# A change to a kernel

A Trainium2 kernel in Tile for eight cores. Each change is traced through the code before it is run; then its result is given, and at the end why.

## The inputs

From the reference program:

~~~python
D_MODEL = 1024
BATCH = 1
SEQ = 2048
DEPTH = 1
W_A = D_MODEL // 2
CONV_A_WIDTH = 31
DIFF_HEAD_DIM = 64
N_DIFF_HEADS = 4
W_B = N_DIFF_HEADS * 2 * DIFF_HEAD_DIM
W_C = D_MODEL // 2
CONV_C_WIDTH = 3
N_BRANCH = 3
Q_BLOCK = 128
NORM_EPS = 1e-6
SUBLN_EPS = 1e-5
SPLIT_SIZES = (W_A, W_A, W_A,
               W_B, W_B, W_B, W_B,
               W_C, W_C, W_C, W_C,
               N_BRANCH * D_MODEL)
N_IN = sum(SPLIT_SIZES)
SPLIT_IDX = tuple(int(i) for i in np.cumsum(SPLIT_SIZES)[:-1])
kernel_name = "hybrid_conformer_diffattn_shortconv_gated"
_drawn_inputs = setup_float32
def setup_float32(seed: int = 0) -> dict:
    key = jax.random.key(0)
    ks = jax.random.split(key, 20)
    f32 = jnp.float32
    nrm = lambda k, shape, scale: jax.random.normal(k, shape, f32) * scale
    return {
        "x": jax.random.normal(ks[0], (BATCH, SEQ, D_MODEL), f32),
        "norm_g": 1.0 + nrm(ks[1], (DEPTH, D_MODEL), 0.05),
        "w_in": nrm(ks[2], (DEPTH, D_MODEL, N_IN), D_MODEL ** -0.5),
        "gate_b": nrm(ks[3], (DEPTH, N_BRANCH * D_MODEL), 0.02),
        "conv_a_w": nrm(ks[4], (DEPTH, CONV_A_WIDTH, W_A), CONV_A_WIDTH ** -0.5),
        "conv_a_b": nrm(ks[5], (DEPTH, W_A), 0.02),
        "ln_a_g": 1.0 + nrm(ks[6], (DEPTH, W_A), 0.05),
        "ln_a_b": nrm(ks[7], (DEPTH, W_A), 0.02),
        "w_a_out": nrm(ks[8], (DEPTH, W_A, D_MODEL), W_A ** -0.5),
        "lam_q1": nrm(ks[9], (DEPTH, DIFF_HEAD_DIM), 0.1),
        "lam_k1": nrm(ks[10], (DEPTH, DIFF_HEAD_DIM), 0.1),
        "lam_q2": nrm(ks[11], (DEPTH, DIFF_HEAD_DIM), 0.1),
        "lam_k2": nrm(ks[12], (DEPTH, DIFF_HEAD_DIM), 0.1),
        "subln_g": 1.0 + nrm(ks[13], (DEPTH, 2 * DIFF_HEAD_DIM), 0.05),
        "w_b_out": nrm(ks[14], (DEPTH, W_B, D_MODEL), W_B ** -0.5),
        "conv_c_w": nrm(ks[15], (DEPTH, CONV_C_WIDTH, W_C), CONV_C_WIDTH ** -0.5),
        "w_c_out": nrm(ks[16], (DEPTH, W_C, D_MODEL), W_C ** -0.5),
        "w_o": nrm(ks[17], (DEPTH, D_MODEL, D_MODEL), D_MODEL ** -0.5),
        "final_g": 1.0 + nrm(ks[18], (D_MODEL,), 0.05),
    }
def setup_float32(seed=0):
    import zlib
    import numpy as np
    out = dict(_drawn_inputs(seed))
    spreads = {}
    factors = {'gate_b': 8.0,
     'conv_a_b': 8.0,
     'ln_a_g': 5.205,
     'ln_a_b': 24.757,
     'lam_q1': 30.025,
     'lam_k1': 44.299,
     'lam_k2': 34.584,
     'subln_g': 4.714,
     'lam_q2': 8.0}
    for name, (base, spread) in spreads.items():
        noise = np.random.default_rng([zlib.crc32(name.encode()), seed]).standard_normal(out[name].shape)
        drawn = base * np.exp(spread * noise) if base else spread * noise
        out[name] = __import__('jax').numpy.asarray(drawn.astype(out[name].dtype))
    for name, factor in factors.items():
        out[name] = (out[name] * factor).astype(out[name].dtype)
    return out
def setup_inputs():
    return {k: jnp.asarray(v).astype(jnp.bfloat16) for k, v in setup_float32(0).items()}
~~~

## The kernel

This version passes the check below.

~~~python
from concourse import mybir
import concourse.bass as bass
from concourse.masks import make_identity
BF = mybir.dt.bfloat16
F32 = mybir.dt.float32
AX = mybir.AxisListType
AF = mybir.ActivationFunctionType
ALU = mybir.AluOpType
NEG = -1.0e30
G = [list(range(8))]
SHARD = ("core_a", "core_b", "hbm")
PE_ = mybir.EngineType.PE
ACT_ = mybir.EngineType.Activation
DVE_ = mybir.EngineType.DVE
DEPTH = 3
FILL = 41
def input_shard_spec():
    return {
        "x": (None, SHARD, None),
        "conv_a_w": (None, None, SHARD),
    }
def kernel(tc, ins, outs):
    nc = tc.nc
    with (
        tc.sbuf_pool(name="const", bufs=1) as cp,
        tc.sbuf_pool(name="wseg", bufs=7) as wp,
        tc.sbuf_pool(name="tmp", bufs=2) as tp,
        tc.sbuf_pool(name="tmpa", bufs=4) as ta,
        tc.sbuf_pool(name="pexp", bufs=4) as xp,
        tc.psum_pool(name="pmm", bufs=2) as pmm,
        tc.psum_pool(name="ps1", bufs=1) as ps1,
        tc.psum_pool(name="ps2", bufs=2) as ps2,
        tc.psum_pool(name="po", bufs=2) as pop,
        tc.sbuf_pool(name="shared", bufs=1) as sp,
        tc.sbuf_pool(name="evp", bufs=2) as ep,
    ):
        steps = body(tc, nc, ins, outs[0], cp, wp, tp, ta, xp, pmm, ps1, ps2, pop, sp, ep)
        with tc.manual_schedule(engines={PE_, DVE_, ACT_}):
            next(steps)
        with tc.manual_schedule(engines={PE_}):
            env = next(steps)
        with tc.manual_schedule(engines={PE_, DVE_, ACT_}):
            finish_t1(tc, env)
def body(tc, nc, ins, out, cp, wp, tp, ta, xp, pmm, ps1, ps2, pop, sp, ep):
    V, S, P, T = nc.vector, nc.scalar, nc.gpsimd, nc.tensor
    xt = cp.tile([128, 2, 1024], BF, name="xt")
    nc.sync.dma_start(out=xt[:, 0, :], in_=ins["x"][0, 0:128, :])
    ng = cp.tile([128, 8], BF, name="ng")
    nc.scalar.dma_start(out=ng[:], in_=ins["norm_g"].rearrange("o (p k) -> p (o k)", k=8))
    nc.sync.dma_start(out=xt[:, 1, :], in_=ins["x"][0, 128:256, :])
    loads = []
    def after(i, j):
        tc.add_manual_dep(i.ins, j.ins.name, mybir.DependencyInfo(mybir.DependencyClass.Sync, mybir.DependencyReason.DATA), reason="order")
    def load(o, i):
        ld = nc.sync.dma_start(out=o, in_=i).ins
        if len(loads) >= DEPTH:
            tc.add_manual_dep(ld, loads[-DEPTH].name, mybir.DependencyInfo(mybir.DependencyClass.Sync, mybir.DependencyReason.DATA), reason="bounded prefetch")
        loads.append(ld)
    def load_seg(s):
        w = wp.tile([128, 8, 512], BF, name="wseg")
        src = ins["w_in"][0, :, s * 512:(s + 1) * 512].rearrange("(p k) c -> p k c", k=8)
        for h in range(2):
            load(w[:, 4 * h:4 * h + 4], src[:, 4 * h:4 * h + 4])
        return w
    def load_out(n):
        w = wp.tile([128, 4, 1024], BF, name="wseg")
        pat = "(b p) d -> p b d" if n == "w_b_out" else "(p b) d -> p b d"
        src = ins[n][0].rearrange(pat, b=4)
        for h in range(2):
            load(w[:, 2 * h:2 * h + 2], src[:, 2 * h:2 * h + 2])
        return w
    segs = {}
    for s in (3, 4, 5, 1, 0):
        segs[s] = load_seg(s)
    mhalf = cp.tile([128, 1], F32, name="mhalf")
    P.memset(mhalf[:], -0.5)
    warm = cp.tile([128, 1], F32, name="warm")
    S.activation(warm[:], mhalf[:], AF.Exp)
    ident = cp.tile([128, 128], BF, name="ident")
    P.memset(ident[:], 0.0)
    identd = P.affine_select(out=ident[:], in_=ident[:], compare_op=ALU.not_equal, fill=1.0, base=0, pattern=[[-1, 128]], channel_multiplier=1)
    QT = cp.tile([65, 2048], BF, name="QT")
    KT = cp.tile([65, 2048], BF, name="KT")
    QT2 = cp.tile([128, 2048], BF, name="QT2")
    KT2 = cp.tile([128, 2048], BF, name="KT2")
    VV = cp.tile([128, 16, 129], BF, name="VV")
    wt = cp.tile([128, 512], BF, name="wt")
    V.memset(wt[:], 0.0)
    V.memset(VV[:, :, 128:129], 1.0)
    after(P.memset(KT[64:65, :], 1.0), identd)
    rx = cp.tile([128, 4, 260], BF, name="rx")
    V.memset(rx[:, :, 0:4], 0.0)
    hr = cp.tile([128, 9, 8], BF, name="hr")
    V.memset(hr[:, 0:1, :], 0.0)
    mcols = []
    for j in range(4):
        mc = cp.tile([128, 65], BF, name=f"mcol{j}")
        V.memset(mc[:], 0.0)
        mcols.append(mc)
    def rsq(o, i, pr=slice(0, 128)):
        n = i.shape[1]
        P.tensor_tensor(out=o[pr], in0=i[pr], in1=mhalf[pr].to_broadcast([pr.stop - pr.start, n]), op=ALU.pow)
    def keep_warm(n):
        wm = ps1.tile([128, 2, 512], F32, name="s1")
        for _ in range(n):
            T.matmul(wm[:, 0, :], ident[:], wt[:], start=True, stop=True)
    keep_warm(4)
    hT = cp.tile([128, 8, 256], BF, name="hT")
    hraw = sp.tile([128, 8, 256], BF, name="hraw", tag="shA")
    junk = sp.tile([128, 2, 1024], BF, name="junk", tag="shB")
    ss = cp.tile([128, 2], F32, name="ss")
    ng32 = cp.tile([128, 8], F32, name="ng32")
    V.tensor_copy(ng32[:], ng[:])
    id32 = cp.tile([128, 128], F32, name="id32")
    V.tensor_copy(id32[:], ident[:])
    S.activation(junk[:, 0, :], xt[:, 0, :], AF.Square, accum_out=ss[:, 0:1])
    pts = []
    for t in range(2):
        pt = pmm.tile([128, 8, 128], BF, name="mm")
        for k in range(8):
            T.transpose(pt[:, k, :], xt[:, t, k:1024:8], ident[:])
        pts.append(pt)
    keep_warm(3)
    for t, k in ((0, 0), (0, 4), (1, 0), (1, 4)):
        if (t, k) == (1, 0):
            for kk in range(4):
                S.activation(hraw[:, kk, 128:256], pts[1][:, kk, :], AF.Copy, scale=ng32[:, kk:kk + 1])
        else:
            V.tensor_tensor(out=hraw[:, k:k + 4, t * 128:(t + 1) * 128], in0=pts[t][:, k:k + 4, :], in1=ng[:, k:k + 4].unsqueeze(2).to_broadcast([128, 4, 128]), op=ALU.mult)
    S.activation(junk[:, 1, :], xt[:, 1, :], AF.Square, accum_out=ss[:, 1:2])
    rs = cp.tile([128, 2], F32, name="rs")
    V.tensor_scalar(out=rs[:], in0=ss[:], scalar1=1.0 / 1024, scalar2=1e-6, op0=ALU.mult, op1=ALU.add)
    rsq(rs, rs)
    rsb = []
    for t in range(2):
        rb = tp.tile([128, 128], F32, name="rb")
        P.tensor_copy(rb[:], rs[:, t:t + 1].to_broadcast([128, 128]))
        rsb.append(rb)
    pair = cp.tile([128, 2, 64], F32, name="pair")
    for n in range(2):
        P.tensor_tensor(out=pair[:, n, :], in0=id32[:, 0:64], in1=id32[:, 64:128], op=ALU.add)
    def proj(ps, w, cols, rhs=None):
        for k in range(8):
            T.matmul(ps, w[:, k, cols], hT[:, k, :] if rhs is None else hT[:, k, rhs], start=(k == 0), stop=(k == 7))
    def blk(b):
        return slice(b, 512, 4)
    qs = sp.tile([128, 4, 256], BF, name="qs", tag="shC")
    ks = sp.tile([128, 4, 256], BF, name="ks", tag="shD")
    vs = sp.tile([128, 2, 8, 128], BF, name="vs", tag="shB")
    rsp = ps1.tile([128, 2, 512], F32, name="s1")
    rsf = cp.tile([128, 256], F32, name="rsf")
    for s, dst in ((3, qs), (4, ks)):
        if s == 3:
            pss = [pmm.tile([128, 2, 256], F32, name="mm") for _ in range(2)]
        else:
            pss = [ps2.tile([128, 2, 256], F32, name="s2", tag="s2") for _ in range(2)]
        for kh in (0, 4):
            if s == 3 and kh == 4:
                for t in range(2):
                    T.matmul(rsp[:, 0, t * 128:(t + 1) * 128], rsb[t][:], id32[:], start=True, stop=True)
                S.copy(rsf[:], rsp[:, 0, 0:256])
            for b in range(4):
                for k in range(kh, kh + 4):
                    T.matmul(pss[b // 2][:, b % 2, :], segs[s][:, k, blk(b)], hraw[:, k, :], start=(k == 0 and b % 2 == 0), stop=(k == 7), skip_group_check=True)
        for b2 in range(2):
            V.tensor_tensor(out=dst[:, b2 * 2:b2 * 2 + 2, :], in0=pss[b2][:], in1=rsf[:].unsqueeze(1).to_broadcast([128, 2, 256]), op=ALU.mult)
        hh = slice(0, 4) if s == 3 else slice(4, 8)
        V.tensor_tensor(out=hT[:, hh, :], in0=hraw[:, hh, :], in1=rsf[:].unsqueeze(1).to_broadcast([128, 4, 256]), op=ALU.mult)
    for t in range(2):
        ps = pmm.tile([128, 512], F32, name="mm")
        for k in range(8):
            T.matmul(ps[:], hraw[:, k, t * 128:(t + 1) * 128], segs[5][:, k, :], start=(k == 0), stop=(k == 7))
        S.activation(vs[:, t, 0:8:2, :], ps[:].rearrange("p (h e) -> p h e", h=4), AF.Copy, scale=rs[:, t:t + 1])
        last_v = V.tensor_copy(vs[:, t, 1:8:2, :], vs[:, t, 0:8:2, :])
    with tc.collective(replica_groups=G, shared_outs=[QT[0:64, :], KT[0:64, :], QT2[64:128, :], KT2[64:128, :], VV[:, :, 0:128]], sems=5) as cc:
        i0 = cc.remote_dma_broadcast_einops(QT[0:64, :].rearrange("p (r t) -> p r t", r=8), qs[:], remote_sem=cc.sems[0], rearrange="R (S c) b t -> S (b c) R t", sizes={"c": 16})
        i3 = cc.remote_dma_broadcast_einops(QT2[64:128, :].rearrange("p (r t) -> p r t", r=8), qs[:], remote_sem=cc.sems[3], rearrange="R (S c) b t -> S (b c) R t", sizes={"c": 16})
        i1 = cc.remote_dma_broadcast_einops(KT[0:64, :].rearrange("p (r t) -> p r t", r=8), ks[:], remote_sem=cc.sems[1], rearrange="R (S c) b t -> S (b c) R t", sizes={"c": 16})
        i4 = cc.remote_dma_broadcast_einops(KT2[64:128, :].rearrange("p (r t) -> p r t", r=8), ks[:], remote_sem=cc.sems[4], rearrange="R (S c) b t -> S (b c) R t", sizes={"c": 16})
        i2 = cc.remote_dma_broadcast_einops(VV[:, :, 0:128], vs[:].rearrange("p t s e -> p t (s e)"), remote_sem=cc.sems[2], rearrange="R p t (S e) -> S p (R t) e")
        cc.wait_inc(cc.sems[0], i0, acquire=[QT[0:64, :]])
        cc.wait_inc(cc.sems[1], i1, acquire=[KT[0:64, :]])
        cc.wait_inc(cc.sems[3], i3, acquire=[QT2[64:128, :]])
        cc.wait_inc(cc.sems[4], i4, acquire=[KT2[64:128, :]])
        cc.wait_inc(cc.sems[2], i2, acquire=[VV[:, :, 0:128]])
    par = cp.tile([128, 48], F32, name="par")
    hgb = cp.tile([128, 24], F32, name="hgb")
    maskq = cp.tile([128, 128], BF, name="maskq")
    P.memset(maskq[:], 0.0)
    P.affine_select(out=maskq[:], in_=maskq[:], compare_op=ALU.is_ge, fill=NEG, base=0, pattern=[[-1, 128]], channel_multiplier=1)
    maskk = cp.tile([128, 128], BF, name="maskk")
    P.memset(maskk[:], 0.0)
    P.affine_select(out=maskk[:], in_=maskk[:], compare_op=ALU.is_ge, fill=NEG, base=0, pattern=[[1, 128]], channel_multiplier=-1)
    onesm = cp.tile([128, 128], BF, name="onesm")
    V.memset(onesm[:], 1.0 / 512.0)
    negid = cp.tile([128, 128], BF, name="negid")
    V.tensor_scalar(out=negid[:], in0=ident[:], scalar1=-1.0, scalar2=None, op0=ALU.mult)
    yield
    for s in (8, 9):
        segs[s] = load_seg(s)
    par16 = cp.tile([128, 48], BF, name="par16")
    lamv = cp.tile([128, 4, 64], BF, name="lamv")
    sg = cp.tile([128, 128], BF, name="sg")
    fg = cp.tile([128, 1024], BF, name="fg")
    nc.sync.dma_start(out=par16[:, 24:28], in_=ins["conv_a_b"].rearrange("o (p b) -> p (o b)", b=4))
    nc.sync.dma_start(out=par16[:, 28:32], in_=ins["ln_a_g"].rearrange("o (p b) -> p (o b)", b=4))
    nc.sync.dma_start(out=par16[:, 32:36], in_=ins["ln_a_b"].rearrange("o (p b) -> p (o b)", b=4))
    nc.sync.dma_start(out=par16[:, 36:48].rearrange("p (k b) -> p k b", b=4), in_=ins["conv_c_w"][0].rearrange("k (p b) -> p k b", b=4))
    nc.sync.dma_start(out=par16[:, 0:24].rearrange("p (i b) -> p i b", b=4), in_=ins["gate_b"][0].rearrange("(i p b) -> p i b", b=4, p=128))
    for j, n in enumerate(("lam_q1", "lam_k1", "lam_q2", "lam_k2")):
        nc.sync.dma_start(out=lamv[:, j, :], in_=ins[n][0, :].partition_broadcast(128))
    nc.sync.dma_start(out=sg[:], in_=ins["subln_g"][0, :].partition_broadcast(128))
    Wq = cp.tile([128, 40, 4], BF, name="Wq")
    P.memset(Wq[:], 0.0)
    for j in range(8):
        q0 = max(0, 9 - j)
        k0 = q0 + j - 9
        n = min(40 - q0, 31 - k0)
        nc.sync.dma_start(out=Wq[j * 16:(j + 1) * 16, q0:q0 + n, :], in_=ins["conv_a_w"][0, k0:k0 + n, :].rearrange("k (c b) -> c k b", b=4))
    pidv = nc.vector.partition_id()
    CB, LG, LB, CW = 24, 28, 32, 36
    u = sp.tile([128, 4, 8, 32], BF, name="u", tag="shE")
    for b in range(4):
        ps = pmm.tile([128, 2, 256], F32, name="mm")
        proj(ps[:, 0, :], segs[1], blk(b))
        proj(ps[:, 1, :], segs[0], blk(b))
        tg = ta.tile([128, 256], F32, name="tga", tag="tA")
        S.activation(tg[:], ps[:, 0, :], AF.Tanh, scale=0.5)
        last_u = V.scalar_tensor_tensor(out=u[:, b].rearrange("p j g -> p g j"), in0=tg[:].rearrange("p (g j) -> p g j", j=8), scalar=1.0, in1=ps[:, 1, :].rearrange("p (g j) -> p g j", j=8), op0=ALU.add, op1=ALU.mult)
    with tc.collective(replica_groups=G, shared_outs=[rx[:, b, 4:260] for b in range(4)], sems=4) as cc:
        for b in range(4):
            i0 = cc.remote_dma_broadcast_einops(rx[:, b, 4:260].rearrange("p (r g) -> p r g", r=8), u[:, b], remote_sem=cc.sems[b], rearrange="R (S c) j g -> S (j c) R g", sizes={"c": 16})
        for b in range(4):
            cc.wait_inc(cc.sems[b], i0, acquire=[rx[:, b, 4:260]])
    after(V.tensor_copy(par[:], par16[:]), last_u)
    V.tensor_scalar(out=hgb[:], in0=par[:, 0:24], scalar1=0.5, scalar2=None, op0=ALU.mult)
    E16 = cp.tile([128, 16], BF, name="E16")
    with nc.allow_low_precision("sum of a 0/1 row with a single 1"):
        V.tensor_reduce(out=E16[:], in_=ident[:].rearrange("p (j c) -> p c j", c=16), axis=AX.X, op=ALU.add)
    V.tensor_scalar(out=E16[:], in0=E16[:], scalar1=0.5, scalar2=None, op0=ALU.mult)
    Tm = cp.tile([128, 4, 5, 8, 16], BF, name="Tm")
    for b in range(4):
        for jp in range(8):
            P.tensor_tensor(out=Tm[:, b, :, jp, :], in0=E16[:].unsqueeze(1).to_broadcast([128, 5, 16]), in1=Wq[:, 7 - jp:40:8, b].unsqueeze(2).to_broadcast([128, 5, 16]), op=ALU.mult)
    pc = cp.tile([128, 4, 258], BF, name="pc")
    actc = cp.tile([128, 4, 256], BF, name="actc")
    hs = cp.tile([128, 4, 2], BF, name="hs")
    for s in (2, 11, 12, 7, 10):
        segs[s] = load_seg(s)
    fg2 = cp.tile([128, 512], BF, name="fg2")
    x2 = cp.tile([128, 2, 512], BF, name="x2")
    def load_late():
        nc.sync.dma_start(out=fg[:], in_=ins["final_g"][:].partition_broadcast(128))
        for n in range(2):
            nc.sync.dma_start(out=fg2[n * 64:(n + 1) * 64, :], in_=ins["final_g"][n * 512:(n + 1) * 512].partition_broadcast(64))
            nc.sync.dma_start(out=x2[n * 64:(n + 1) * 64], in_=ins["x"][0, 128:256, n * 512:(n + 1) * 512].rearrange("(g p) c -> p g c", g=2))
    scz = cp.tile([128, 4, 256], BF, name="scz")
    saz = cp.tile([128, 4, 8, 32], BF, name="saz")
    tgt = cp.tile([128, 24, 256], BF, name="tgt")
    ysend = cp.tile([128, 4, 8, 32], BF, name="ysend")
    yr = cp.tile([128, 4, 8, 32], BF, name="yr")
    yb = sp.tile([128, 4, 256], BF, name="yb", tag="shC")
    ycen = cp.tile([128, 4, 256], BF, name="ycen")
    ysq = sp.tile([128, 4, 256], BF, name="ysq", tag="shD")
    vln = cp.tile([128, 2], F32, name="vln")
    za = sp.tile([128, 4, 256], BF, name="za", tag="shE")
    tza = sp.tile([128, 4, 256], F32, name="tza", tag="shB")
    acta = cp.tile([128, 4, 256], BF, name="acta")
    mac = cp.tile([128, 8, 256], BF, name="mac")
    sg4 = cp.tile([128, 128], F32, name="sg4")
    gz = cp.tile([128, 2, 512], BF, name="gz")
    actbT = cp.tile([128, 4, 256], BF, name="actbT")
    mT = sp.tile([128, 8, 256], BF, name="mT", tag="shA")
    osend = cp.tile([128, 8, 128], BF, name="osend0")
    osend2 = [cp.tile([64, 8, 128], BF, name=f"osend2{t}") for t in range(2)]
    orec = [cp.tile([128, 8, 128], BF, name=f"orec{t}") for t in range(2)]
    nlam = cp.tile([128, 1], F32, name="nlam")
    tail = []
    def mm():
        if tail:
            tail.append(1)
            if len(tail) % 2:
                return ps2.tile([128, 512], F32, name="s2", tag="s2")
        return pmm.tile([128, 512], F32, name="mm", tag="mm")
    def gates(w, s):
        for b2 in range(2):
            ps = pmm.tile([128, 2, 256], F32, name="mm")
            for b in range(2):
                proj(ps[:, b, :], w, blk(b2 * 2 + b))
                if b == 0:
                    yield
            for b in range(2):
                d = s * 4 + b2 * 2 + b
                S.activation(tgt[:, d, :], ps[:, b, :], AF.Tanh, bias=hgb[:, d:d + 1], scale=0.5)
            yield
    def gates_t(w, s, t):
        tok = slice(t * 128, (t + 1) * 128)
        ps = mm()
        for b in range(4):
            proj(ps[:, b * 128:(b + 1) * 128], w, blk(b), tok)
            if b == 1:
                yield
        for b in range(4):
            d = s * 4 + b
            S.activation(tgt[:, d, tok], ps[:, b * 128:(b + 1) * 128], AF.Tanh, bias=hgb[:, d:d + 1], scale=0.5)
        yield
    def out_proj(n, act, g0):
        w = load_out(n)
        for d2 in range(4):
            ps = pmm.tile([128, 2, 256], F32, name="mm")
            for d in range(2):
                dd = d2 * 2 + d
                hf, b = dd // 4, dd % 4
                for k in range(4):
                    T.matmul(ps[:, d, :], w[:, k, hf * 512 + b:hf * 512 + 512:4], act[:, k, :], start=(k == 0), stop=(k == 3))
            gd = slice(g0 + d2 * 2, g0 + d2 * 2 + 2)
            md = mac[:, d2 * 2:d2 * 2 + 2, :]
            V.scalar_tensor_tensor(out=md, in0=tgt[:, gd, :], scalar=1.0, in1=ps[:], op0=ALU.add, op1=ALU.mult)
            yield
    def b_z(t):
        ps = mm()
        for k in range(8):
            T.matmul(ps[:], hT[:, k, t * 128:(t + 1) * 128], segs[6][:, k, :], start=(k == 0), stop=(k == 7))
            if k == 3:
                yield
        tb = ta.tile([128, 512], F32, name="tb", tag="tA")
        S.activation(tb[:], ps[:], AF.Tanh, scale=0.5)
        V.scalar_tensor_tensor(out=tb[:], in0=tb[:], scalar=1.0, in1=ps[:], op0=ALU.add, op1=ALU.mult)
        P.tensor_tensor(out=gz[:, t, :].rearrange("p (h e) -> p h e", h=4), in0=tb[:].rearrange("p (h e) -> p h e", h=4), in1=sg4[:].unsqueeze(1).to_broadcast([128, 4, 128]), op=ALU.mult)
        yield
    def a_out(t):
        w = segs["wa"]
        av_ = acta[:].rearrange("p b (j g) -> p b j g", g=32)[:, :, :, t * 16:(t + 1) * 16]
        for hf in range(2):
            ps = mm()
            for b in range(4):
                for k in range(4):
                    T.matmul(ps[:, b * 128:(b + 1) * 128].rearrange("p (j g) -> p j g", g=16), w[:, k, hf * 512 + b:hf * 512 + 512:4], av_[:, k], start=(k == 0), stop=(k == 3))
            mt = ta.tile([128, 4, 128], BF, name="mt", tag="tA")
            for b in range(4):
                V.scalar_tensor_tensor(out=mt[:, b].rearrange("p (g j) -> p j g", j=8), in0=tgt[:, hf * 4 + b, t * 128:(t + 1) * 128].rearrange("p (g j) -> p j g", j=8), scalar=1.0, in1=ps[:, b * 128:(b + 1) * 128].rearrange("p (j g) -> p j g", g=16), op0=ALU.add, op1=ALU.mult)
            md = mac[:, hf * 4:hf * 4 + 4, t * 128:(t + 1) * 128]
            V.tensor_tensor(out=md, in0=md, in1=mt[:], op=ALU.add)
            yield
    def b_out(wb, t0, n):
        tok = slice(t0, t0 + n)
        for hf in range(2):
            ps = mm()
            for b in range(4):
                for k in range(4):
                    T.matmul(ps[:, b * n:(b + 1) * n], wb[:, k, hf * 512 + b:hf * 512 + 512:4], actbT[:, k, tok], start=(k == 0), stop=(k == 3))
            mt = ta.tile([128, 4, n], BF, name="mt", tag="tA")
            V.scalar_tensor_tensor(out=mt[:], in0=tgt[:, 8 + hf * 4:12 + hf * 4, tok], scalar=1.0, in1=ps[:, 0:4 * n].rearrange("p (b t) -> p b t", b=4), op0=ALU.add, op1=ALU.mult)
            V.tensor_tensor(out=mT[:, hf * 4:hf * 4 + 4, tok], in0=mac[:, hf * 4:hf * 4 + 4, tok], in1=mt[:], op=ALU.add)
            yield
    def b_chain(t, pr=slice(0, 128)):
        ov = orec[t][pr].rearrange("p (h m) e -> p h m e", m=2)
        av = ta.tile([128, 4, 128], F32, name="av", tag="tA")
        V.scalar_tensor_tensor(out=av[pr], in0=ov[:, :, 1, :], scalar=nlam[pr], in1=ov[:, :, 0, :], op0=ALU.mult, op1=ALU.add)
        sq = ta.tile([128, 4, 128], F32, name="sq", tag="tA")
        V.tensor_scalar(out=sq[pr], in0=av[pr], scalar1=2.0 ** 65, scalar2=-(2.0 ** 65), op0=ALU.min, op1=ALU.max)
        S.activation(sq[pr], sq[pr], AF.Square, scale=2.0 ** -40)
        yield
        sr = tp.tile([128, 4], F32, name="sr")
        V.tensor_reduce(out=sr[pr], in_=sq[pr], axis=AX.X, op=ALU.add)
        sv = tp.tile([128, 4], F32, name="sv")
        V.tensor_scalar(out=sv[pr], in0=sr[pr], scalar1=1.0 / 128, scalar2=1e-5 * 2.0 ** -80, op0=ALU.mult, op1=ALU.add)
        rsq(sv, sv, pr)
        fin_ok = tp.tile([128, 4], F32, name="finok")
        V.tensor_scalar(out=fin_ok[pr], in0=sr[pr], scalar1=2.0 ** 48, scalar2=2.0 ** -40, op0=ALU.is_lt, op1=ALU.mult)
        yield
        V.tensor_tensor(out=sv[pr], in0=sv[pr], in1=fin_ok[pr], op=ALU.mult)
        ab = tp.tile([128, 4, 128], BF, name="ab")
        for h in range(4):
            V.scalar_tensor_tensor(out=ab[pr, h, :], in0=av[pr, h, :], scalar=sv[pr, h:h + 1], in1=gz[pr, t, h * 128:(h + 1) * 128], op0=ALU.mult, op1=ALU.mult)
        return ab
    def b_transpose(ab, t0, pr=slice(0, 128)):
        n = pr.stop - pr.start
        pt = pmm.tile([128, 1024], BF, name="mm", tag="mm")
        for h in range(4):
            T.transpose(pt[:, h * n:(h + 1) * n], ab[pr, h, :], ident[pr, pr])
        S.copy(actbT[:, :, t0:t0 + n], pt[:, 0:4 * n].rearrange("p (h t) -> p h t", h=4))
    def w_o(wo, t):
        tok = slice(t * 128, (t + 1) * 128)
        y = cp.tile([128, 1024], F32, name="y")
        fs = tp.tile([128, 2], F32, name="fs")
        fin = cp.tile([128, 1024], BF, name=f"fin{t}")
        pss = [mm(), mm()]
        for kh in (0, 4):
            for n in range(2):
                for k in range(kh, kh + 4):
                    T.matmul(pss[n][:], mT[:, k, tok], wo[n][:, k // 4, k % 4, :], start=(k == 0), stop=(k == 7))
                if kh == 4:
                    yn = y[:, n * 512:(n + 1) * 512]
                    V.scalar_tensor_tensor(out=yn, in0=pss[n][:], scalar=0.5, in1=xt[:, t, n * 512:(n + 1) * 512], op0=ALU.mult, op1=ALU.add)
                    S.activation(fin[:, n * 512:(n + 1) * 512], yn, AF.Square, accum_out=fs[:, n:n + 1])
                    if n == 0:
                        P.tensor_tensor(out=yn, in0=yn, in1=fg[:, 0:512], op=ALU.mult)
                yield
        fr = tp.tile([128, 1], F32, name="fr")
        V.tensor_tensor(out=fr[:], in0=fs[:, 0:1], in1=fs[:, 1:2], op=ALU.add)
        V.tensor_scalar(out=fr[:], in0=fr[:], scalar1=1.0 / 1024, scalar2=1e-6, op0=ALU.mult, op1=ALU.add)
        rsq(fr, fr)
        V.tensor_scalar(out=fin[:, 0:512], in0=y[:, 0:512], scalar1=fr[:], scalar2=None, op0=ALU.mult)
        V.scalar_tensor_tensor(out=fin[:, 512:1024], in0=y[:, 512:1024], scalar=fr[:], in1=fg[:, 512:1024], op0=ALU.mult, op1=ALU.mult)
        evs = [ep.tile([128, 8, 512], BF, name="ev") for n in range(2)]
        with tc.collective(replica_groups=G, shared_outs=[e[:] for e in evs], sems=2) as cc:
            for n in range(2):
                i0 = cc.remote_dma_broadcast_einops(evs[n][:], fin[:, n * 512:(n + 1) * 512], remote_sem=cc.sems[n], repeat="R p f -> S p R f")
            for n in range(2):
                cc.wait_inc(cc.sems[n], i0, acquire=[evs[n][:]])
        for n in range(2):
            nc.sync.dma_start(out=out[0].rearrange("(r t p) d -> p r t d", t=2, p=128)[:, :, t, n * 512:(n + 1) * 512], in_=evs[n][:])
    evB = []
    def w_o64(wo, g):
        tok = slice(128 + 64 * g, 192 + 64 * g)
        ps = mm()
        for k in range(8):
            for n in range(2):
                T.matmul(ps[n * 64:(n + 1) * 64, :], mT[:, k, tok], wo[n][:, k // 4, k % 4, :], start=(k == 0), stop=(k == 7), skip_group_check=True)
        yield
        y = ta.tile([128, 512], F32, name="y2", tag="tA")
        fs = tp.tile([128, 1], F32, name="fs2")
        fin = cp.tile([128, 512], BF, name=f"fin2{g}")
        V.scalar_tensor_tensor(out=y[:], in0=ps[:], scalar=0.5, in1=x2[:, g, :], op0=ALU.mult, op1=ALU.add)
        S.activation(fin[:], y[:], AF.Square, accum_out=fs[:])
        yield
        pq = mm()
        T.matmul(pq[:, 0:1], pair[:].rearrange("p n t -> p (n t)"), fs[:], start=True, stop=True)
        fr = tp.tile([128, 1], F32, name="fr")
        V.tensor_scalar(out=fr[:], in0=pq[:, 0:1], scalar1=1.0 / 1024, scalar2=1e-6, op0=ALU.mult, op1=ALU.add)
        rsq(fr, fr)
        yield
        fi = V.scalar_tensor_tensor(out=fin[:], in0=y[:], scalar=fr[:], in1=fg2[:], op0=ALU.mult, op1=ALU.mult)
        ev = ep.tile([128, 8, 512], BF, name="ev")
        with tc.collective(replica_groups=G, shared_outs=[ev[:]], sems=1) as cc:
            i0 = cc.remote_dma_broadcast_einops(ev[:], fin[:], remote_sem=cc.sems[0], repeat="R p f -> S p R f")
            cc.wait_inc(cc.sems[0], i0, acquire=[ev[:]])
        if g == 0:
            evB.append(ev)
            return
        for e, gg, n in ((evB[0], 0, 0), (evB[0], 0, 1), (ev, 1, 0), (ev, 1, 1)):
            st = nc.sync.dma_start(out=out[0].rearrange("(r t p) d -> p r t d", t=4, p=64)[:, :, 2 + gg, n * 512:(n + 1) * 512], in_=e[n * 64:(n + 1) * 64])
            if gg == 0:
                after(st, fi)
    def filler():
        for b in range(4):
            ps = pmm.tile([128, 2, 256], F32, name="mm")
            proj(ps[:, 0, :], segs[8], blk(b))
            yield
            proj(ps[:, 1, :], segs[9], blk(b))
            ccs = ta.tile([128, 256], F32, name="ccs", tag="tA")
            S.copy(ccs[:], ps[:, 0, :])
            V.tensor_tensor(out=pc[:, b, 2:258], in0=ccs[:], in1=ps[:, 1, :], op=ALU.mult)
            yield
        P.tensor_copy(hs[:], pc[:, :, 256:258])
        with tc.collective(replica_groups=G, shared_outs=[hr[:, 1:9, :]], sems=1) as cc:
            i0 = cc.remote_dma_broadcast_einops(hr[:, 1:9, :], hs[:].rearrange("p b t -> p (b t)"), remote_sem=cc.sems[0], repeat="R p f -> S p R f")
            cc.wait_inc(cc.sems[0], i0, acquire=[hr[:, 1:9, :]])
        for b2 in range(2):
            ps = pmm.tile([128, 2, 256], F32, name="mm")
            for b in range(2):
                proj(ps[:, b, :], segs[2], blk(b2 * 2 + b))
                if b == 0:
                    yield
            tz2 = ta.tile([128, 2, 256], F32, name="tz2", tag="tA")
            S.activation(tz2[:], ps[:], AF.Tanh, scale=0.5)
            for b in range(2):
                V.scalar_tensor_tensor(out=saz[:, b2 * 2 + b].rearrange("p j g -> p g j"), in0=tz2[:, b].rearrange("p (g j) -> p g j", j=8), scalar=1.0, in1=ps[:, b].rearrange("p (g j) -> p g j", j=8), op0=ALU.add, op1=ALU.mult)
            yield
        w0, w1 = segs[11], segs[12]
        yield from gates(w0, 0)
        for b2 in range(2):
            ps = pmm.tile([128, 2, 256], F32, name="mm")
            for b in range(2):
                bb = b2 * 2 + b
                for m in range(5):
                    T.matmul(ps[:, b, :], Tm[:, bb, m].rearrange("p j c -> p (j c)"), rx[:, bb, m:m + 256], start=(m == 0), stop=(m == 4))
            S.copy(ysend[:, b2 * 2:b2 * 2 + 2].rearrange("p b r g -> p b (r g)"), ps[:])
            yield
        with tc.collective(replica_groups=G, shared_outs=[yr[:, b] for b in range(4)], sems=4) as cc:
            for b in range(4):
                i0 = cc.remote_dma_broadcast_einops(yr[:, b], ysend[:, b], remote_sem=cc.sems[b], rearrange="R (j c) S g -> S (R c) j g", sizes={"c": 16})
            for b in range(4):
                cc.wait_inc(cc.sems[b], i0, acquire=[yr[:, b]])
        w4 = load_seg(15)
        yield from gates(w1, 1)
        w5 = load_seg(16)
        V.tensor_copy(pc[:, :, 0:2], hr[:, bass.ds(pidv, 1), :].rearrange("p o (b t) -> p (o b) t", t=2))
        for b in range(4):
            cv = ta.tile([128, 256], F32, name="cv", tag="tA")
            S.activation(cv[:], pc[:, b, 0:256], AF.Copy, scale=par[:, CW + b:CW + 1 + b])
            for k in (1, 2):
                V.scalar_tensor_tensor(out=cv[:], in0=pc[:, b, k:k + 256], scalar=par[:, CW + 4 * k + b:CW + 1 + 4 * k + b], in1=cv[:], op0=ALU.mult, op1=ALU.add)
            ps = pmm.tile([128, 2, 256], F32, name="mm")
            proj(ps[:, 0, :], segs[7], blk(b))
            yield
            proj(ps[:, 1, :], segs[10], blk(b))
            tz = ta.tile([128, 256], F32, name="tz", tag="tA")
            S.activation(tz[:], ps[:, 1, :], AF.Tanh, scale=0.5)
            V.scalar_tensor_tensor(out=scz[:, b, :], in0=tz[:], scalar=1.0, in1=ps[:, 1, :], op0=ALU.add, op1=ALU.mult)
            V.tensor_tensor(out=cv[:], in0=cv[:], in1=ps[:, 0, :], op=ALU.mult)
            V.scalar_tensor_tensor(out=actc[:, b, :], in0=cv[:], scalar=0.5, in1=scz[:, b, :], op0=ALU.mult, op1=ALU.mult)
            yield
        yrf = yr[:].rearrange("p b j g -> p b (j g)")
        for b in range(4):
            S.activation(yb[:, b, :], yrf[:, b, :], AF.Identity, bias=par[:, CB + b:CB + 1 + b])
        it = gates(w4, 4)
        yield next(it)
        pst = pmm.tile([128, 512], F32, name="mm")
        for b in range(4):
            T.matmul(pst[:, 0:256], onesm[:], yb[:, b, :], start=(b == 0), stop=(b == 3))
        V.tensor_tensor(out=ycen[:], in0=yb[:], in1=pst[:, 0:256].unsqueeze(1).to_broadcast([128, 4, 256]), op=ALU.subtract)
        S.activation(ysq[:], ycen[:], AF.Square)
        yield from it
        pvr = pmm.tile([128, 512], F32, name="mm")
        for t in range(2):
            for b in range(4):
                T.matmul(pvr[:, t:t + 1], ysq[:, b, t * 128:(t + 1) * 128], onesm[:, 0:1], start=(b == 0), stop=(b == 3))
        V.tensor_scalar(out=vln[:], in0=pvr[:, 0:2], scalar1=1e-6, scalar2=None, op0=ALU.add)
        rsq(vln, vln)
        rbs = []
        for t in range(2):
            rb = tp.tile([128, 128], F32, name="rb")
            P.tensor_copy(rb[:], vln[:, t:t + 1].to_broadcast([128, 128]))
            rbs.append(rb)
        it = gates(w5, 5)
        yield next(it)
        yield next(it)
        prl = pmm.tile([128, 512], F32, name="mm")
        for t in range(2):
            T.matmul(prl[:, t * 128:(t + 1) * 128], rbs[t][:], id32[:], start=True, stop=True)
        V.tensor_tensor(out=ycen[:], in0=ycen[:], in1=prl[:, 0:256].unsqueeze(1).to_broadcast([128, 4, 256]), op=ALU.mult)
        for b in range(4):
            S.activation(za[:, b, :], ycen[:, b, :], AF.Identity, bias=par[:, LB + b:LB + 1 + b], scale=par[:, LG + b:LG + 1 + b])
        S.activation(tza[:], za[:], AF.Tanh, scale=0.5)
        V.scalar_tensor_tensor(out=tza[:], in0=tza[:], scalar=1.0, in1=za[:], op0=ALU.add, op1=ALU.mult)
        last_a = V.scalar_tensor_tensor(out=acta[:], in0=tza[:], scalar=0.25, in1=saz[:].rearrange("p b j g -> p b (j g)"), op0=ALU.mult, op1=ALU.mult)
        yield from it
        yield from out_proj("w_c_out", actc, 16)
        lp = cp.tile([128, 2, 64], F32, name="lp")
        lpi = V.tensor_tensor(out=lp[:], in0=lamv[:, 0:4:2, :], in1=lamv[:, 1:4:2, :], op=ALU.mult)
        ls = cp.tile([128, 2], F32, name="ls")
        after(lpi, last_a)
        V.tensor_reduce(out=ls[:], in_=lp[:], axis=AX.X, op=ALU.add)
        le = cp.tile([128, 2], F32, name="le")
        S.activation(le[:], ls[:], AF.Exp)
        V.tensor_tensor(out=nlam[:], in0=le[:, 1:2], in1=le[:, 0:1], op=ALU.subtract)
        V.tensor_scalar(out=nlam[:], in0=nlam[:], scalar1=-0.2, scalar2=None, op0=ALU.add)
        after(V.tensor_scalar(out=sg4[:], in0=sg[:], scalar1=0.4, scalar2=None, op0=ALU.mult), last_a)
        segs[6] = load_seg(6)
        yield from b_z(0)
        wa = load_out("w_a_out")
        segs["wa"] = wa
        yield from a_out(0)
        load_late()
        segs[13], segs[14] = load_seg(13), load_seg(14)
        segs["wb"] = load_out("w_b_out")
        for n in range(2):
            w = wp.tile([128, 2, 4, 512], BF, name="wseg")
            for hf in range(2):
                load(w[:, hf], ins["w_o"][0, hf * 512:(hf + 1) * 512, n * 512:(n + 1) * 512].rearrange("(p b) c -> p b c", b=4))
            wo.append(w)
        ch0 = b_chain(0)
        next(ch0)
        next(ch0)
        ab0 = last(ch0)
        yield from gates_t(segs[13], 2, 0)
        yield from gates_t(segs[14], 3, 0)
        b_transpose(ab0, 0)
        yield
        yield from b_out(segs["wb"], 0, 128)
        yield from w_o(wo, 0)
        yield from b_z(1)
        yield from a_out(1)
        ab1 = last(b_chain(1, slice(0, 64)))
        b_transpose(ab1, 128, slice(0, 64))
        yield
    def last(g):
        try:
            while True:
                next(g)
        except StopIteration as e:
            return e.value
    wo = []
    fl = filler()
    steps = [0, 0]
    def fill_even():
        steps[0] += 1
        while steps[1] * 50 < steps[0] * FILL:
            next(fl, None)
            steps[1] += 1
    def fill(n=1):
        for _ in range(n):
            next(fl, None)
    chunks = [[0, 2, 4, 6], [8, 10, 12, 14], [1, 3, 5, 7], [9, 11, 13, 15]]
    def pass1(c):
        for j, i in enumerate(chunks[c]):
            ng_ = (i + 8) // 8
            mx = tp.tile([128, 2], F32, name="mx")
            for g in range(ng_):
                t = min(8, i + 1 - 8 * g)
                kb0 = 8 * g
                s1 = ps1.tile([128, 2, 512], F32, name="s1")
                qa = QT[0:64, i * 128:(i + 1) * 128]
                qb = QT2[64:128, i * 128:(i + 1) * 128]
                last = (g == ng_ - 1)
                h = (t + 1) // 2
                dst = mx[:, g:g + 1] if ng_ == 2 else mcols[j][:, 64:65]
                if t == 1:
                    T.matmul(s1[:, 0, 0:128], qa, KT[0:64, kb0 * 128:(kb0 + 1) * 128], start=True, stop=False)
                    T.matmul(s1[:, 0, 0:128], ident[:], maskq[:], start=False, stop=True)
                    V.tensor_reduce(out=dst, in_=s1[:, 0, 0:128], axis=AX.X, op=ALU.max)
                else:
                    k1 = kb0 + t - h
                    T.matmul(s1[:, 0, 0:h * 128], qa, KT[0:64, kb0 * 128:(kb0 + h) * 128], start=True, stop=True)
                    T.matmul(s1[:, 1, 0:h * 128], qb, KT2[64:128, k1 * 128:(k1 + h) * 128], start=True, stop=not last)
                    if last:
                        T.matmul(s1[:, 1, (h - 1) * 128:h * 128], ident[:], maskq[:], start=False, stop=True)
                    V.tensor_reduce(out=dst, in_=s1[:, :, 0:h * 128], axis=AX.XY, op=ALU.max)
                yield
            if ng_ == 2:
                V.tensor_reduce(out=mcols[j][:, 64:65], in_=mx[:], axis=AX.X, op=ALU.max)
        yield
        pm = pmm.tile([128, 512], F32, name="mm")
        for j in range(4):
            T.matmul(pm[0:65, j * 128:(j + 1) * 128], mcols[j][:], negid[:], start=True, stop=True)
        i = chunks[c][0]
        S.copy(QT[64:65, :].rearrange("p (i t) -> p i t", t=128)[:, i:i + 7:2, :], pm[64:65, :].rearrange("p (i t) -> p i t", t=128))
        yield
    p1s = [pass1(c) for c in range(4)]
    for _ in p1s[0]:
        fill(2)
    for _ in range(4):
        next(p1s[1])
        fill()
    plan = [[1] * 6, [2] * 6 + [3] * 10, [], []]
    QV = QT[:].rearrange("p (i t) -> p i t", t=128)
    for c in range(4):
        oa = pop.tile([128, 2, 129], F32, name="o")
        ob = pop.tile([128, 2, 129], F32, name="o")
        ot = [oa[:, 0, :], oa[:, 1, :], ob[:, 0, :], ob[:, 1, :]]
        if c < 2:
            tiles, w, h = chunks[c], 128, 0
        else:
            tiles, w, h = chunks[2] + chunks[3], 64, (c - 2) * 64
        nb, per = len(tiles), 128 // w
        nkb = tiles[-1] + 1
        prev = None
        def pv(pe, kb, j0):
            for p in range(j0 // per, 4):
                j = max(j0, p * per)
                sub = (j - p * per) * w
                T.matmul(ot[p][sub:128, :], pe[:, j * w:(p + 1) * 128], VV[:, kb, :], start=(kb == 0 and p % 2 == 0), stop=(kb == tiles[p * per + per - 1]), skip_group_check=True)
        done1 = 0
        for kb in range(nkb):
            j0 = sum(1 for i in tiles if i < kb)
            s2 = ps2.tile([128, nb, w], F32, name="s2", tag="s2")
            diag = kb == tiles[j0]
            T.matmul(s2[:, j0:nb, :], KT[:, kb * 128:(kb + 1) * 128], QV[:, tiles[j0]:tiles[-1] + 1:2, h:h + w], start=True, stop=not diag)
            if diag:
                T.matmul(s2[:, j0, :], ident[:], maskk[:, h:h + w], start=False, stop=True)
            pe = xp.tile([128, 512], BF, name="pe")
            S.activation(pe[:, j0 * w:512], s2[:, j0:nb, :], AF.Exp, scale=0.125)
            fill_even()
            want = -(-(kb + 1) * len(plan[c]) // nkb)
            while done1 < want:
                next(p1s[plan[c][done1]], None)
                done1 += 1
            if prev is not None:
                pv(*prev)
            prev = (pe, kb, j0)
        fill_even()
        pv(*prev)
        if c == 0:
            for _ in p1s[1]:
                pass
        if c == 1:
            for q in (2, 3):
                for _ in p1s[q]:
                    pass
        for x, ox in enumerate((oa, ob)):
            rl = tp.tile([128, 2], F32, name="rl")
            V.reciprocal(rl[:], ox[:, :, 128])
            for m in range(per):
                pr = slice(m * w, (m + 1) * w)
                if c < 2:
                    od = osend[:, c * 4 + x * 2:c * 4 + x * 2 + 2, :]
                else:
                    od = osend2[c - 2][:, x * 4 + m:x * 4 + 4:2, :]
                if (x + m) % 2 == 0:
                    for z in range(2):
                        S.activation(od[:, z, :], ox[pr, z, 0:128], AF.Copy, scale=rl[pr, z:z + 1])
                else:
                    V.tensor_tensor(out=od, in0=ox[pr, :, 0:128], in1=rl[pr].unsqueeze(2).to_broadcast([w, 2, 128]), op=ALU.mult)
        if c > 0:
            src, dst = (osend[:], orec[0][:]) if c == 1 else (osend2[c - 2][:], orec[1][h:h + 64])
            with tc.collective(replica_groups=G, shared_outs=[dst], sems=1) as cc:
                i0 = cc.remote_dma_broadcast_einops(dst, src, remote_sem=cc.sems[0], rearrange="R p S e -> S p R e")
                cc.wait_inc(cc.sems[0], i0, acquire=[dst])
    for _ in fl:
        pass
    tail.append(1)
    yield dict(locals())
def finish_t1(tc, e):
    gates_t, b_chain, b_out, w64, segs, wo, keep_warm = (e[n] for n in ("gates_t", "b_chain", "b_out", "w_o64", "segs", "wo", "keep_warm"))
    run = lambda g: [None for _ in g]
    pr = slice(64, 128)
    ch = b_chain(1, pr)
    run(gates_t(segs[13], 2, 1))
    run(gates_t(segs[14], 3, 1))
    bo = b_out(segs["wb"], 128, 64)
    next(ch)
    next(bo)
    next(ch)
    next(bo)
    ab = e["last"](ch)
    wb_, wc = w64(wo, 0), w64(wo, 1)
    next(wb_)
    keep_warm(3)
    e["b_transpose"](ab, 192, pr)
    next(wb_)
    bo = b_out(segs["wb"], 192, 64)
    next(bo)
    next(wb_)
    next(bo)
    run(wb_)
    run(wc)
~~~

## The check

Each version is built for the chip and then run in the instruction-level simulator with its race detector on. The run must end, and the outputs must be finite and agree with the reference within bounds. A version can fail by a data race, a semaphore race, a deadlock, NaN or inf, wrong values, a read of memory that it has not written, or a refusal by the build. The simulator fills memory that was never written with NaN and refuses most reads of bytes that still belong to an earlier tile. Tile gives a tile its slot at its first write; tiles of one tag take their slots in the order in which the code first writes them, while other ready work may be reordered; a deadlock over slots is found when the kernel is built.

## Change 1, to the kernel above

~~~diff
--- before.py
+++ after.py
@@ -13,7 +13,7 @@
 ACT_ = mybir.EngineType.Activation
 DVE_ = mybir.EngineType.DVE
 DEPTH = 3
-FILL = 41
+RATE = [50, 50, 50, 16]
 def input_shard_spec():
     return {
         "x": (None, SHARD, None),
@@ -571,9 +571,9 @@
         yield
         yield from b_out(segs["wb"], 0, 128)
         yield from w_o(wo, 0)
+        ab1 = last(b_chain(1, slice(0, 64)))
         yield from b_z(1)
         yield from a_out(1)
-        ab1 = last(b_chain(1, slice(0, 64)))
         b_transpose(ab1, 128, slice(0, 64))
         yield
     def last(g):
@@ -585,9 +585,9 @@
     wo = []
     fl = filler()
     steps = [0, 0]
-    def fill_even():
-        steps[0] += 1
-        while steps[1] * 50 < steps[0] * FILL:
+    def fill_even(c):
+        steps[0] += RATE[c]
+        while steps[1] * 50 < steps[0]:
             next(fl, None)
             steps[1] += 1
     def fill(n=1):
@@ -662,7 +662,7 @@
                 T.matmul(s2[:, j0, :], ident[:], maskk[:, h:h + w], start=False, stop=True)
             pe = xp.tile([128, 512], BF, name="pe")
             S.activation(pe[:, j0 * w:512], s2[:, j0:nb, :], AF.Exp, scale=0.125)
-            fill_even()
+            fill_even(c)
             want = -(-(kb + 1) * len(plan[c]) // nkb)
             while done1 < want:
                 next(p1s[plan[c][done1]], None)
@@ -670,7 +670,7 @@
             if prev is not None:
                 pv(*prev)
             prev = (pe, kb, j0)
-        fill_even()
+        fill_even(c)
         pv(*prev)
         if c == 0:
             for _ in p1s[1]:
~~~

### Trace

1. The diff, hunk by hunk.
 - `FILL = 41` goes and `RATE = [50, 50, 50, 16]` comes: a Python list.
 - In `filler`, `ab1 = last(b_chain(1, slice(0, 64)))` moves above `b_z(1)` and `a_out(1)`. It touches `orec[1]`, `nlam`, `gz`, the tag `tA`, and `sr`, `sv`, `finok`, `ab` of `tp`.
 - `fill_even(c)` adds `RATE[c]` to `steps[0]`; the test becomes `steps[1] * 50 < steps[0]`.
 - Two call sites pass `c`. This moves filler work among attention steps, and with it the `mm` tiles of `pmm`.

2. Names first. `FILL` had one reader, inside `fill_even`, which now reads `RATE`. Both calls lie in the `for c in range(4)` loop, so the index is 0 to 3.

3. How far does the filler get? Filler yields in order: projections of 8 and 9 give 8, `saz` 4 (12), gates of 11 4 (16), `Tm` 2 (18), gates of 12 4 (22), short conv 8 (30), gates of 15 4 (34), gates of 16 4 (38), `out_proj` 4 (42), `b_z(0)` 2 (44), `a_out(0)` 2 (46), `gates_t` twice 4 (50), the bare yield (51), `b_out` 2 (53), `w_o` 4 (57).

4. Calls of `next(fl)`: `p1s[0]` yields 4+1+1 = 6 times with `fill(2)`, so 12, then 4 more, so 16. Passes have `nkb` 7, 15, 16, 16, so 8, 16, 17, 17 calls of `fill_even`. At rate 50 each call is one step: 24 after c=0, 40 after c=1, 57 after c=2. In c=3, `steps[0]` runs from 2050 by 16 to 2322; the first call gives 2066 against 41*50 = 2050, so one step; the last leaves `steps[1]` = 47, six steps in all. The remainder is drained by `for _ in fl`.

5. Is `orec[1][0:64]` traced as written before the moved chain reads it? The chain sits after yield 57, so it runs in step 58, in c=3. The collective with `dst` = `orec[1][h:h + 64]`, h=0, is traced at the end of c=2, with `cc.wait_inc(..., acquire=[dst])`. That order holds. `b_chain(0)` runs in step 47, after the c=1 collective at step 40; `orec[0]` is there too.

6. Could two open `mm` tiles block? `w_o` holds `pss = [mm(), mm()]` across steps 54 to 57, both slots of `pmm`. A `pm` of `pass1` in between would wait on matmuls placed later on the tensor engine. But `plan[2]` is empty and the c==1 branch exhausts `p1s[2]` and `p1s[3]`, so no `pm` comes there. No cycle from this.

7. Slots of the moved chain. `av` and `sq` take two of the four `tA` slots and end inside the chain, ahead of `tb` of `b_z(1)`. `ab1` is the second `ab` of a tag with two slots, and `b_transpose` still reads it later. Nothing queues wrongly.

8. Remaining reads of the chain. `nlam` is written after `out_proj`, earlier in the filler. The last loop has `in1=gz[pr, t, h * 128:(h + 1) * 128]` with pr = 0:64, t = 1. Who writes `gz[:, 1, :]`? The only writer of `gz` is in `b_z(t)`: `P.tensor_tensor(out=gz[:, t, :]...`. `b_z(0)` wrote plane 0 only; `b_z(1)` is now the statement after the chain.

9. Could laziness postpone the read? `last` loops `next(g)` until `StopIteration`, so all four `scalar_tensor_tensor` instructions are issued in step 58 before `b_z(1)` begins. Dependencies follow that order: the later Pool write of `gz[:, 1, :]` becomes a write after a read and waits. No schedule can put it first. No memset or other write covers `gz`, and it is a `const` tile with its own 2 KiB per partition. So 64 partitions by 512 bf16 are read unwritten, certainly.

10. Consequence: the fill is NaN, so `ab1` would be NaN, then `actbT[:, :, 128:192]` and the first half of output tile 1. `finish_t1` uses pr = 64:128 after `b_z(1)`, so its half of plane 1 is written.

11. Weighing: pacing and slots trace clean, while the moved chain meets unwritten `gz` bytes on every schedule. The fault first met is the read itself; the NaN is its trail. The forecast is a failure as a read of memory never written, with NaN as the second way it may be named.

Verdict before the run: it reads memory that it has not written, or goes out of bounds (chance of passing: 3 in 100).

### Result

The version read memory that it had not written, or went out of bounds.

~~~text
concourse.bass_interp.WorkerFailure: Worker process crashed during simulation: 1 (exit code 1), 2 (exit code 1), 3 (exit code 1), 4 (exit code 1), 6 (exit code 1), 7 (exit code 1), 8 (exit code 1)
Worker 1 raised RuntimeError: Attempt to read data for sbuf tensor gz_564 (id: 86) accessed memory that's uninitialized
(The other workers' errors are in this exception's `raised`, and on stderr.)
~~~

## Trying a fix

Steps 8 and 9 found this fault: `gz_564` in worker 1's RuntimeError is the tile `gz`, whose plane 1 the moved chain reads before `b_z(1)` writes it. The repair puts the chain directly after `b_z(1)`, still ahead of `a_out(1)`, and keeps the pacing.

~~~diff
--- before.py
+++ after.py
@@ -572,6 +572,6 @@
         yield from b_out(segs["wb"], 0, 128)
         yield from w_o(wo, 0)
+        yield from b_z(1)
         ab1 = last(b_chain(1, slice(0, 64)))
-        yield from b_z(1)
         yield from a_out(1)
         b_transpose(ab1, 128, slice(0, 64))
~~~

`gz[:, 1, :]` is written before the chain reads it, and the `orec[1][0:64]` collective is traced at the end of c=2. The `tA` order becomes `tb`, `av`, `sq`, `mt`; four slots hold these, and `av` waits only on c=2 sends, so no cycle appears. Yield counts are unchanged. The remaining risk is a fault from the new pacing that the first failure hid, which weighs little. Chance of passing: 90 in 100.

The patched version passed the check.

The run confirms that `gz` is written before the chain reads it, and that pacing and order pass together; the patched version was not run on a chip. The patch cures the fault, giving up the chain's start ahead of `b_z(1)`. Two `next` calls on a `b_chain(1, ...)` could precede `b_z(1)`, as with `ch0` (not run). The forecast's "`av` waits only on c=2 sends" is false: `scalar=nlam[pr]` is another input, written earlier. The forecast's `tA` list also counts `mt` once, but `a_out(1)` makes two, so the second takes a slot over again; the last reader of `tb` is the Pool write of `gz` traced before it.

## Why change 1 failed

The deciding rule is given under The check: a version fails by a read of memory that it has not written. In the first kernel `yield from b_z(1)` stood above the chain and protected these reads.

A chip would be harmed too: the code multiplies `av` by whatever those bytes hold and never recomputes `ab1`, so 64 tokens of the core's block would depend on them (not run).

The trace in hindsight. The forecast was right. Steps 8 and 9 decided it and hold: one asks who writes `gz[:, 1, :]`, the other closes the escape through laziness or reordering. The counts of steps 3 to 5 hold as well: the chain started in call 58 of the filler, in c=3. In the patched version `b_z(1)` takes calls 58 and 59, so the chain starts in call 60, still in c=3. The NaN of step 10 was not reached, since the read itself stopped the run.

To carry over. When a call that drains a generator is moved above another call, list every buffer plane it reads and find its writer: a write to plane 0 of `gz` says nothing about plane 1.
